# A change to a kernel

A Trainium2 kernel in raw Bass. Each change is traced through the code before it is run; then its result is given, and at the end why.

## The inputs

From the reference program:

~~~python
D_MODEL = 1024
BATCH = 1
SEQ = 1024
DEPTH = 1
ML_WIDTH = D_MODEL // 2
ML_HEADS = 4
ML_HEAD_DIM = ML_WIDTH // ML_HEADS
ML_CHUNK = 128
G_WIDTH = D_MODEL // 4
G_HEADS = 4
G_HEAD_DIM = G_WIDTH // G_HEADS
G_CHUNK = 128
C_WIDTH = D_MODEL // 4
C_GROUPS = 4
CONV_WIDTH = 31
MIX_WIDTH = ML_WIDTH + G_WIDTH + C_WIDTH
P_IN = 4 * ML_WIDTH + 2 * ML_HEADS + 2 * G_WIDTH + 2 * C_WIDTH
N_EXPERTS = 16
N_GROUPS = 4
EXPERTS_PER_GROUP = N_EXPERTS // N_GROUPS
TOP_K = 2
D_EXPERT = D_MODEL // 2
DEEPNORM_ALPHA = (2.0 * DEPTH) ** 0.25
DEEPNORM_BETA = (8.0 * DEPTH) ** -0.25
LN_EPS = 1e-5
kernel_name = "hybrid_mlstm_gmlp_conv_groupmoe_deepnorm"
~~~

The reference program's inputs, by name, type and shape:

~~~text
x: float32 [1, 1024, 1024]
w_in: float32 [1, 1024, 3080]
b_in: float32 [1, 3080]
mlstm_norm_w: float32 [1, 512]
gmlp_norm_w: float32 [1, 256]
gmlp_norm_b: float32 [1, 256]
gmlp_ws: float32 [1, 4, 128, 128]
gmlp_bs: float32 [1, 4, 128]
conv_w: float32 [1, 31, 256]
conv_b: float32 [1, 256]
conv_norm_w: float32 [1, 256]
conv_norm_b: float32 [1, 256]
w_out: float32 [1, 1024, 1024]
ln1_w: float32 [1, 1024]
ln1_b: float32 [1, 1024]
router_w: float32 [1024, 16]
router_b: float32 [16]
w_gate: float32 [1, 16, 1024, 512]
w_up: float32 [1, 16, 1024, 512]
w_down: float32 [1, 16, 512, 1024]
ln2_w: float32 [1, 1024]
ln2_b: float32 [1, 1024]
~~~

## The kernel

This version passes the check below. Parts that the changes do not touch are left out, as marked.

~~~python
from contextlib import ExitStack
import concourse.bass as bass
import numpy as np
from concourse import mybir
F32 = mybir.dt.float32
F32R = mybir.dt.float32r
I32 = mybir.dt.int32
BF16 = mybir.dt.bfloat16
ALU = mybir.AluOpType
AF = mybir.ActivationFunctionType
AX = mybir.AxisListType
P = 128
D = 1024
SEQ = 1024
KC = D // P
T = SEQ // P
# ... lines 17 to 23 left out
NE = 16
# ... lines 25 to 28 left out
ALPHA = 2.0 ** 0.25
LN_EPS = 1e-5
ML_EPS = 1e-6
# ... lines 32 to 45 stand in the diff
PRIMED = 1
class Chunk:
    def __init__(self, c, n, r):
        self.c, self.n, self.r, self.b = c, n, r, n % 2
    def plus(self, d):
        n = self.n + d
        return Chunk(self.c + d, n, self.r + (n // 2 - self.n // 2))
def chunk_steps(eng, step, own=None):
# ... lines 54 to 68 left out
class Links:
    def __init__(self, eng, sem, name):
        self.eng, self.sem, self.n = eng, sem, 0
# ... lines 72 to 74 left out
    def done(self, ins):
        self.n += 1
        ins.then_inc(self.sem, 1)
        return self.base + self.n
    def link(self, ins):
        self.eng.wait_ge(self.sem, self.done(ins))
# ... lines 81 to 85 left out
def hybrid_kernel(nc, x, w_in, b_in, mlstm_norm_w, gmlp_norm_w, gmlp_norm_b, gmlp_ws, gmlp_bs,
# ... lines 87 to 89 left out
    with ctx:
        def sb(name, shape, dt=F32):
            return ctx.enter_context(nc.sbuf_tensor(name, shape, dt))
        def sem(name):
            return ctx.enter_context(nc.semaphore(name))
        def dram(name, shape, dt=F32):
            return nc.dram_tensor(name, shape, dt, kind="Internal").ap()
        x_tiles = x[0].rearrange("(t p) n -> t p n", p=P)
        out_tiles = out[0].rearrange("(t p) n -> t p n", p=P)
        win_v = w_in[0].rearrange("(p k) n -> p k n", k=KC)
        wout_v = w_out[0].rearrange("(k p) n -> k p n", p=P)
        gate_v = w_gate[0].rearrange("e (p k) n -> e p k n", k=KC)
        up_v = w_up[0].rearrange("e (p k) n -> e p k n", k=KC)
        down_v = w_down[0].rearrange("e (a p f) n -> e p a f n", a=2, p=P)
        k_dram = dram("k_scratch", (SEQ, MLW))
        v_dram = dram("v_scratch", (SEQ, MLW))
        og_dram = dram("og_scratch", (SEQ, MLW))
# ... lines 107 to 114 stand in the diff
        xT = WR[:, 0:16384].rearrange("p (h k n) -> p h k n", h=2, k=KC)
        wc = WR[:, 16384:24576].rearrange("p (h k n) -> p h k n", h=2, k=KC)
        wo = xT
        wg = wc
        wu = WR[:, 0:8192].rearrange("p (h k n) -> p h k n", h=2, k=KC)
        wd = WR[:, 8192:16384].rearrange("p (h k n) -> p h k n", h=2, k=FC)
        arena = sb("arena", [P, 12352 + 2048])
        stage = arena[:, 0:12288].rearrange("p (s n) -> p s n", s=UNITS)
        cpad = arena[:, 8192:8192 + 2 * 1056].rearrange("p (f n) -> p f n", f=2)
# ... lines 124 to 128 left out
        used = {"a": 0, "b": 0, "c": 0, "d": 0}
        def at(phase, *shape):
            n = int(np.prod(shape))
            o = used[phase]
            used[phase] = o + n
            assert used[phase] <= NF, (phase, used[phase])
            v = work[:, o:o + n]
            if len(shape) == 2:
                v = v.rearrange("p (a b) -> p a b", a=shape[0])
            elif len(shape) == 3:
                v = v.rearrange("p (a b c) -> p a b c", a=shape[0], b=shape[1])
            return v
        ident = sb("ident", [P, P])
        tri = sb("tri", [P, P])
        ones = sb("ones", [P, P])
        small = sb("small", [P, SMALL])
        small_used = [0]
        def sm(*shape):
            n = int(np.prod(shape))
            o = small_used[0]
            small_used[0] = o + n
            assert o + n <= SMALL, o + n
            v = small[:, o:o + n]
            if len(shape) == 2:
                v = v.rearrange("p (a b) -> p a b", a=shape[0])
            elif len(shape) == 3:
                v = v.rearrange("p (a b c) -> p a b c", a=shape[0], b=shape[1])
            return v
# ... lines 157 to 166 left out
        gatew = sm(2, T)
        st_a = sm(T, 6)
        mv_a = sm(T, 2)
        rs_a = sm(T)
        st_b = sm(HEADS, 6)
        mv_b = sm(HEADS, 2)
        rs_b = sm(HEADS)
        den = sm(HEADS)
        st_c = sm(2, 6)
        mv_c = sm(2)
# ... lines 177 to 192 stand in the diff
        mlw = at("a", MLW)
        gnw = at("a", 2, GW)
        wsT = at("a", HEADS, P)
# ... lines 196 to 227 left out
        x1s, x1T = rows[:, 1], rows[:, 2]
# ... lines 229 to 231 left out
        mx = at("c", T)
        whole = arena[:, 12352:14400].bitcast(BF16)
        hot_lo = whole[:, 0:2 * T * P].rearrange("p (i n) -> p i n", n=P)
        hot_hi = whole[:, 2 * T * P:2 * T * (P + 64)].rearrange("p (i n) -> p i n", n=64)
# ... lines 236 to 243 left out
        partf = at("c", 2, 2, T)
        hot_tile = at("c", 2 * T, 32)
# ... lines 246 to 257 stand in the diff
        def by_rows(v):
            return v.partition_broadcast(P)
        bias_loads = [(b_tm[:, i, 0:w], by_rows(b_in[0, c:c + w])) for i, (c, w) in
                       enumerate(((C_GATE, 2 * HEADS + GW), (C_GV, GW), (C_K, MLW), (C_V, MLW), (C_O, MLW)))]
# ... lines 262 to 271 left out
        st_full = [sem(f"stage{i}_loaded") for i in range(UNITS)]
        small_in, bias_in = sem("small_loaded"), sem("first_bias_loaded")
        made = sem("constants_made")
        xt_ready, xt_hi, xt_lo = sem("x_transposed"), sem("x_hi"), sem("x_lo")
        w_hi, w_lo, w_free = sem("weights_hi"), sem("weights_lo"), sem("weights_used")
        proj_done, proj_read = sem("projected"), sem("projection_read")
        act_done = sem("projection_activated")
        og_ready = sem("output_gate_ready")
        ev_out = [sem(f"spill{i}_stored") for i in range(4)]
        dve_own, act_own = sem("dve_own"), sem("act_own")
        ws_ready, ws_read = sem("ws_transposed"), sem("ws_copied")
        gv_stats, gv_rstd, z_ready, z_mixed, hb_ready, hb_out = (
            sem(n) for n in ("gv_stats", "gv_rstd", "z_ready", "z_mixed", "hb_ready", "hb_stored"))
        g_ln, g_logf, g_sums, g_u, g_uT, g_cm, g_back, g_m, g_bc, g_w, g_we, g_wk, g_nmT, g_nm, nm_out = (
            sem(n) for n in ("gate_log", "logf_ready", "gate_sums", "gate_u", "gate_u_transposed",
                             "cummax_ready", "cummax_back", "m_ready", "m_broadcast", "gate_args", "gate_weights",
                             "state_weights", "negM_transposed", "negM_rows", "negM_stored"))
        cv_sum, cv_mid, cv_sq, cv_var, cv_rstd, cv_norm, cv_done = (
            sem(n) for n in ("conv_sums", "conv_centred", "conv_squares", "conv_variance", "conv_rstd",
# ... lines 291 to 297 stand in the diff
            sem(n) for n in ("k_transposed", "kT_copied", "negM_masked", "decays_ready", "scores_ready",
                             "weighted_scores_ready", "numerators_ready", "inter_scaled", "numerators_summed",
                             "weighted_v_ready", "state_products_ready", "state_updated"))
        h_stats, h_std, ha_ready, hT_ps, xr_hi, xr_lo, y_half = (
            sem(n) for n in ("head_stats", "head_deviation", "ha_ready", "h_transposed", "h_hi", "h_lo", "out_projected"))
        r_stats, r_std, x1_ready, x1_out, x1T_ps, x1T_sb, lg_ps, lg_read = (
            sem(n) for n in ("ln1_stats", "ln1_deviation", "x1_ready", "x1_stored", "x1_transposed", "x1T_copied",
                             "logits_ready", "logits_read"))
        ln1_in, ln2_in = sem("ln1_rows_loaded"), sem("ln2_rows_loaded")
        rt_exp, dispatch_ready, rank_ps, hot_ready, tok_ps, tok_ready = (
            sem(n) for n in ("router_exp", "dispatch_ready", "ranks_ready", "one_hots_ready", "tokens_summed", "tokens_ready"))
# ... lines 309 to 321 stand in the diff
            eng.wait_ge(signal, count)
            eng.sem_inc(waits_passed, 1)
# ... lines 324 to 348 left out
        def each_tile(eng, regs, body, own=None):
            g_reg, low, high = (eng.alloc_register(f"{regs}_{n}") for n in ("tile", "counts", "later_counts"))
            eng.reg_mov(g_reg, 0)
            for i, reg in enumerate((low, high)):
                eng.reg_mov(reg, eng.value_load(ntiles[0:1, i:i + 1], min_val=0, max_val=WORD))
            if own:
                own.settle()
            def one(e, last, more):
                if own:
                    own.settle()
                body(e, eng.snap(g_reg, min_val=0, max_val=TILES_MAX - 1), last, more)
                if own:
                    own.settle()
                eng.reg_add(g_reg, g_reg, 1)
            def expert(e, more):
                extra = eng.snap(eng.snap(low) & (T - 1), min_val=0, max_val=T - 1)
                eng.reg_mov(low, (eng.snap(low) >> 3) + ((eng.snap(high) & (T - 1)) << 21))
                eng.reg_mov(high, eng.snap(high) >> 3)
                with eng.If(extra > 0):
                    with eng.Fori(0, extra):
                        one(e, False, more)
                one(e, True, more)
            with eng.Fori(0, NE - 1) as i:
                expert(eng.snap(i, min_val=0, max_val=NE - 2), True)
            expert(NE - 1, False)
            if own:
                own.settle()
            return eng.snap(g_reg, min_val=NE, max_val=TILES_MAX)
        def load_unit(sp, e, u):
            sp.dma_start(unit_slot(u), unit_source(e, u)).then_inc(st_full[u], 16)
        def sp_experts(sp):
            sp.wait_ge(hT_ps, T)
# ... lines 381 to 387 stand in the diff
                e = sp.snap(i, min_val=1, max_val=NE - 1)
# ... lines 389 to 420 stand in the diff
                    pool.wait_ge(xe_in, 16 * j)
                pool.tensor_copy(tok1, tok[:, bass.ds(j, 1)]).then_inc(idx_ready, 1)
                if not first:
                    pool.wait_ge(xeT_ps, j)
                if first:
                    pool.wait_ge(idx_ready, 1)
                else:
# ... lines 428 to 457 stand in the diff
            flat = disp.rearrange("p t e -> p (t e)")
            pe.matmul(bank(0)[:, 0:n], stri, flat, start=True, stop=False)
# ... lines 460 to 478 left out
            def body(e, g, last_tile, more):
                pe.wait_ge(xe_lo, g + 1)
                for k in range(KC):
                    if k % 2 == 0:
                        pe.wait_ge(xw_lo, e * UNITS + k // 2 + 1)
                    for i, (hx, hw) in enumerate(PASSES):
                        last = pe.matmul(bank(0), XR[:, hx, k, :], wg[:, hw, k, :], start=(k == 0 and i == 0), stop=(k == KC - 1 and i == 2))
                    if last_tile and k % 2 == 1 and k < KC - 1:
                        last.then_inc(xw_used, 1)
                last.then_inc(gate_ps, 1)
                for a in range(2):
                    for k in range(KC):
                        if a == 0 and k % 2 == 0:
                            pe.wait_ge(xw_lo, e * UNITS + 4 + k // 2 + 1)
                        if a == 1 and k == KC // 2:
                            transpose_hidden(g, 0)
                        for i, (hx, hw) in enumerate(PASSES):
                            last = pe.matmul(bank(up_bank[a])[:, 0:DH2], XR[:, hx, k, :], wu[:, hw, k, a * DH2:(a + 1) * DH2],
                                             start=(k == 0 and i == 0), stop=(k == KC - 1 and i == 2))
                        if a == 1 and last_tile and k % 2 == 1 and k < KC - 1:
                            last.then_inc(xw_used, 1)
                    last.then_inc(up_ps, 1)
                transpose_rows(g + 1)
                transpose_hidden(g, 1)
                pe.wait_ge(y_sb, PRIMED + g)
                for f in range(FC):
                    if f % 2 == 0:
                        pe.wait_ge(hr_lo, 2 * g + f // 2 + 1)
                    pe.wait_ge(xw_lo, e * UNITS + 8 + f + 1)
                    for i, (hx, hw) in enumerate(PASSES):
                        for half in range(2):
                            last = pe.matmul(bank(2 + half), HR[:, hx, f, :], wd[:, hw, f, half * 512:half * 512 + 512],
                                             start=(f == 0 and i == 0), stop=(f == FC - 1 and i == 2))
# ... lines 512 to 517 stand in the diff
            act.wait_ge(lg_read, PRIMED + T)
            act.activation(rt[:, 0], logits, AF.Exp, scale=-1.0).then_inc(rt_exp, 1)
            def split_hi(e, u, before):
# ... lines 521 to 523 left out
                act.activation(unit_split(u, 0), unit_slot(u), AF.Copy).then_inc(xw_hi, 1)
# ... lines 525 to 527 left out
            def rows_hi(j):
                act.wait_ge(xeT_ps, j + 1)
                act.activation(XR[:, 0], psum[:, 4:6, :].rearrange("p a (k n) -> p (a k) n", n=P), AF.Copy).then_inc(xe_hi, 1)
# ... lines 531 to 533 left out
            def hidden_hi(g, a):
                act.wait_ge(hidT_ps, 2 * g + a + 1)
                act.activation(HR[:, 0, 2 * a:2 * a + 2], bank(hidT_bank[a])[:, 0:DH2].rearrange("p (f n) -> p f n", f=2), AF.Copy).then_inc(hr_hi, 1)
            def body(e, g, last_tile, more):
                def split(*units):
                    if last_tile and more:
                        for u in units:
                            split_hi(e + 1, u, (e, g))
                act.wait_ge(gate_ps, g + 1)
                act.activation(sil, bank(0), AF.Silu).then_inc(sil_sb, 1)
                split(0, 1)
                hidden_hi(g, 0)
                split(2)
                hidden_hi(g, 1)
                split(3)
                act.wait_ge(up_ps, 2 * g + 2)
                rows_hi(g + 1)
# ... lines 551 to 573 stand in the diff
            def grp(v):
                return v.rearrange("p t (g e) -> p (t g) e", g=NG)
            def over(v, n):
                return v.unsqueeze(2).to_broadcast([P, T, n])
            dve.tensor_copy(ones_bf, ones[:, :])
            dve.tensor_tensor(stri, tri[:, :], ident[:, :], ALU.subtract)
# ... lines 580 to 607 left out
            dve.tensor_tensor(disp, rtv(3), rtv(4), ALU.add).then_inc(dispatch_ready, 1)
# ... lines 609 to 620 left out
            own.link(dve.tensor_copy(sloti[:, :, :], slot))
            own.link(dve.tensor_scalar(parts[:, 0], sloti[:, :, :], P - 1, None, ALU.bitwise_and))
            own.link(dve.tensor_scalar(parts[:, 1], sloti[:, :, :], 7, None, ALU.logical_shift_right))
            own.link(dve.tensor_copy(partf, parts[:, :, :, :]))
            dve.tensor_tensor(hot_lo, i_lo.unsqueeze(1).to_broadcast([P, 2 * T, P]),
                              partf[:, 0].rearrange("p a t -> p (a t)").unsqueeze(2).to_broadcast([P, 2 * T, P]), ALU.is_equal)
            own.link(dve.tensor_tensor(hot_tile, i_lo[:, 0:32].unsqueeze(1).to_broadcast([P, 2 * T, 32]),
# ... lines 628 to 634 stand in the diff
            own.link(dve.tensor_reduce(packed_sum, packing, AX.X, ALU.add))
            dve.tensor_copy(ntiles[0:1, 0:2], packed_sum)
            dve.tensor_scalar(ntiles[0:1, 2:3], cnt[0:1, 3, NE - 1:NE], 1.0 / P, None, ALU.mult)
# ... lines 638 to 647 stand in the diff
            def rows_lo(j):
# ... lines 649 to 655 stand in the diff
                split_lo(0, u)
            def hidden(g, a):
                half = slice(a * DH2, (a + 1) * DH2)
                dve.wait_ge(up_ps, 2 * g + a + 1)
                dve.wait_ge(sil_sb, g + 1)
                dve.tensor_tensor(hid[:, half], sil[:, half], bank(up_bank[a])[:, 0:DH2], ALU.mult).then_inc(hid_sb, 1)
            def hidden_lo(g, a):
                dve.wait_ge(hr_hi, 2 * g + a + 1)
                dve.tensor_tensor(HR[:, 1, 2 * a:2 * a + 2], bank(hidT_bank[a])[:, 0:DH2].rearrange("p (f n) -> p f n", f=2),
                                  HR[:, 0, 2 * a:2 * a + 2].bitcast(F32), ALU.subtract).then_inc(hr_lo, 1)
            def body(e, g, last_tile, more):
                def split(*units):
                    if last_tile and more:
                        for u in units:
                            split_lo(e + 1, u)
                hidden(g, 0)
                split(0)
                hidden_lo(g, 0)
                hidden(g, 1)
                split(1)
                hidden_lo(g, 1)
                split(2, 3)
# ... lines 678 to 708 stand in the diff
                sp.dma_start(stage[:, t, :], x_tiles[t]).then_inc(st_full[t], 16)
            load_x_tile(0)
            n = 0
# ... lines 712 to 721 left out
                    for t in range(1, T):
                        load_x_tile(t)
            for k in range(KC):
# ... lines 725 to 730 stand in the diff
                sp.dma_start(kin[b], k_dram[rng, :].rearrange("p (h n) -> p h n", h=HEADS)).then_inc(kq_in[b], 16)
                sp.dma_start(qin[b], q_dram[:, :, rng]).then_inc(kq_in[b], 16)
                sp.dma_start(vau[b][:, :, 0:DH], v_dram[rng, :].rearrange("p (h n) -> p h n", h=HEADS)).then_inc(v_in[b], 16)
            def load_nm(ch):
                sp.dma_start(nm[ch.b], nm_dram[bass.ds(ch.c * HEADS, HEADS), :].partition_broadcast(P)).then_inc(nm_in[ch.b], 16)
            def load_og_hb(ch):
                b, rng = ch.b, bass.ds(ch.c * P, P)
                sp.dma_start(hbin[b], hb_dram[rng, :]).then_inc(og_hb_in[b], 16)
                sp.dma_start(og[b], og_dram[rng, :].rearrange("p (h n) -> p h n", h=HEADS)).then_inc(og_hb_in[b], 16)
            def load_x(ch):
# ... lines 741 to 747 stand in the diff
                    sp.wait_ge(ii_ps, ch.c + 1)
                    load_nm(ahead)
# ... lines 750 to 758 left out
            first = Chunk(0, 0, 0)
# ... lines 760 to 773 left out
            for i, v in enumerate((ln1_w, ln1_b)):
                sp.dma_start(ln1[:, i, :], v[0].partition_broadcast(P)).then_inc(ln1_in, 16)
            sp.dma_start(rw, router_w.rearrange("(p k) e -> p k e", k=KC)).then_inc(ln1_in, 16)
            chunk_steps(sp, step)
            sp_experts(sp)
        @block.gpsimd
        def _(pool):
            own = Links(pool, sem("pool_own"), "pool_links")
            for s in (lg_read, x1_out, x1T_ps, lg_ps, y_sb, y_out):
                pool.sem_inc(s, PRIMED)
            pool.memset(ones[:, :], 1.0)
            own.link(pool.memset(ident[:, :], 0.0))
            pool.affine_select(out=ident[:, :], in_=ident[:, :], compare_op=ALU.not_equal, fill=1.0, base=0,
                               pattern=[[-1, P]], channel_multiplier=1).then_inc(made, 1)
            pool.affine_select(out=tri[:, :], in_=ones[:, :], compare_op=ALU.is_ge, fill=0.0, base=0,
                               pattern=[[1, P]], channel_multiplier=-1).then_inc(made, 1)
            for i in range(NE // 2):
                pool.memset(place[:, i:i + 1], float(T ** i))
            pool.iota(i_lo, pattern=[[1, P]], base=0, channel_multiplier=0, allow_small_or_imprecise_dtypes=True)
# ... lines 793 to 796 left out
            for dst, src in small_loads:
                pool.dma_start(dst, src).then_inc(small_in, 16)
            pool.wait_ge(small_in, 16 * SMALL_LOADS)
            pool.affine_select(out=wsl, in_=wsl, compare_op=ALU.is_ge, fill=0.0, base=0,
                               pattern=[[0, HEADS], [-1, P]], channel_multiplier=1).then_inc(made, 1)
            def mask(ch):
                v = nm[ch.b]
                pool.wait_ge(nm_in[ch.b], 16 * ch.r + 16)
                pool.tensor_tensor(v, v, nmask.unsqueeze(1).to_broadcast([P, HEADS, P]), ALU.add).then_inc(nm_masked, 1)
            def weigh_v(ch):
# ... lines 807 to 810 left out
                pool.tensor_tensor(vw, vau[b], w4[:, 0, bass.ds(ch.c * HEADS, HEADS)].unsqueeze(2).to_broadcast([P, HEADS, DH + 1]),
                                   ALU.mult).then_inc(vw_sb, 1)
# ... lines 813 to 853 left out
        def _(pe):
            pe.wait_ge(made, 2)
# ... lines 856 to 888 left out
            pe.wait_ge(made, 3)
# ... lines 890 to 896 left out
            pe.matmul(bank(5)[:, NC_:2 * NC_], ones[:, :], gt[:, 2, :], start=True, stop=True).then_inc(g_sums, 1)
# ... lines 898 to 913 left out
            pe.matmul(bank(5)[:, 64:64 + 2 * NC_], ones[0:1, :], grow[0:1, 1:3, :], start=True, stop=True).then_inc(g_bc, 1)
# ... lines 915 to 944 left out
            def numerators(ch):
# ... lines 946 to 952 left out
                if ch.n >= 2:
                    pe.wait_ge(lg_read, PRIMED + c - 2)
# ... lines 955 to 981 left out
            def transpose_x1(ch):
                pe.wait_ge(ln1_in, 48)
# ... lines 984 to 986 left out
                else:
                    pe.wait_ge(num_sb, T)
                    pe.wait_ge(lg_read, PRIMED + ch.c)
                for k in range(KC):
                    last = pe.transpose(psum[:, 2 + k // 4, (k % 4) * P:(k % 4 + 1) * P], x1s[:, k:D:KC], ident[:, :])
                last.then_inc(x1T_ps, 1)
            def route(ch):
# ... lines 994 to 996 left out
                last.then_inc(lg_ps, 1)
# ... lines 998 to 1037 left out
        def _(act):
            own = Links(act, act_own, "act_links")
            def x_hi(t):
                act.wait_ge(xt_ready, t + 1)
                b = 4 + 2 * (t % 2)
                act.activation(xT[:, 0, :, t * P:(t + 1) * P], psum[:, b:b + 2, :].rearrange("p a (k n) -> p (a k) n", n=P),
                               AF.Copy).then_inc(xt_hi, 1)
# ... lines 1045 to 1116 left out
            def scale_inter(ch):
# ... lines 1118 to 1120 left out
                for h in range(HEADS):
                    o = (h % 2) * (DH + 1)
                    last = act.activation(num[:, h, :], psum[:, 4 + h // 2, o:o + DH + 1], AF.Copy,
                                          scale=w4[:, 2, bass.ds(ch.c * HEADS + h, 1)])
                last.then_inc(inter_sb, 1)
            def deviation(dst, var, eps, stats, count, signal):
                act.wait_ge(stats, count)
                act.activation(dst, var, AF.Sqrt, bias=eps).then_inc(signal, 1)
            def copy_x1T(ch):
                act.wait_ge(x1T_ps, PRIMED + ch.c + 1)
                act.wait_ge(lg_ps, PRIMED + ch.c)
                act.activation(x1T, psum[:, 2:4, :].rearrange("p a n -> p (a n)"), AF.Copy).then_inc(x1T_sb, 1)
            def split_h(ch):
# ... lines 1134 to 1139 left out
                act.activation(hi[:, 6:8, :], acc[:, :, bass.ds(ch.c * P, P)], AF.Copy).then_inc(xr_hi, 1)
# ... lines 1141 to 1174 left out
        def _(dve):
            own = Links(dve, dve_own, "dve_links")
            own.link(dve.memset(gT[:, 2, :], 0.0))
            def x_lo(t):
                dve.wait_ge(xt_hi, t + 1)
                b = 4 + 2 * (t % 2)
                dve.tensor_tensor(xT[:, 1, :, t * P:(t + 1) * P], psum[:, b:b + 2, :].rearrange("p a (k n) -> p (a k) n", n=P),
                                  xT[:, 0, :, t * P:(t + 1) * P].bitcast(F32), ALU.subtract).then_inc(xt_lo, 1)
            def split_lo(g, u):
                n, width = 4 * g + u, GROUPS[g][1]
                dve.wait_ge(w_hi, n + 1)
                dve.tensor_tensor(wc[:, 1, 2 * u:2 * u + 2, 0:width],
                                  staged_unit(n)[:, 0:2 * width].rearrange("p (k n) -> p k n", k=2),
                                  wc[:, 0, 2 * u:2 * u + 2, 0:width].bitcast(F32), ALU.subtract).then_inc(w_lo, 1)
# ... lines 1189 to 1198 left out
            for g in range(2):
                for t in range(T):
# ... lines 1201 to 1211 left out
                    dve.tensor_tensor(ev[:, t % 2, 0:GW], bank(t % 4)[:, o:o + GW], b_tm[:, g, o:o + GW], ALU.add).then_inc(proj_read, 1)
                    if g == 0 and t + 2 < T:
                        x_lo(t + 2)
                    if g == 1 and t == 3:
                        dve.wait_ge(g_ln, 1)
                        dve.scalar_tensor_tensor(tab(2), f_pre, 0.0, tab(1), ALU.min, ALU.subtract).then_inc(g_logf, 1)
# ... lines 1218 to 1228 left out
            def gate_sums():
# ... lines 1230 to 1233 left out
                dve.tensor_tensor(gt[:, 6, :], gt[:, 4, :], uS, ALU.add).then_inc(g_u, 1)
            for j in range(JOBS):
# ... lines 1236 to 1241 left out
                if f >= 2:
                    dve.tensor_scalar(acc[:, f - 2, half * 512:half * 512 + 512], bank(j % 4), bq_fm[:, 4 + f:5 + f], None,
                                      ALU.add).then_inc(proj_read, 1)
                else:
                    dve.wait_ge(act_done, 2 * T + 4)
                    dve.scalar_tensor_tensor(cpad[:, f, TAPS - 1 + half * 512:TAPS - 1 + half * 512 + 512], bank(j % 4),
                                             bq_fm[:, 4 + f:5 + f], acc[:, f, half * 512:half * 512 + 512],
                                             ALU.add, ALU.mult).then_inc(proj_read, 1)
# ... lines 1250 to 1263 left out
            def z_norm():
# ... lines 1265 to 1269 left out
                dve.tensor_tensor(gvs, gvs, gnw[:, 1:2, :].to_broadcast([P, T, GW]), ALU.add).then_inc(z_ready, 1)
# ... lines 1271 to 1284 left out
            def mix_z(h):
                dve.wait_ge(z_mixed, h + 1)
                v = ug[:, :, h * GHD:(h + 1) * GHD]
                dve.scalar_tensor_tensor(v, bank((4, 6, 7, 4)[h]).rearrange("p (t n) -> p t n", t=T), bs_col[:, h:h + 1], v,
                                         ALU.add, ALU.mult).then_inc(hb_ready, 1)
            def gate_args():
# ... lines 1291 to 1298 left out
                dve.tensor_scalar(gt[:, 0, :], gt[:, 7, :], -1.0, None, ALU.mult).then_inc(g_w, 1)
            def weigh_og(j):
                s = j % 4
                dve.wait_ge(act_done, 2 * T + 4 + j + 1)
                dve.tensor_tensor(ev[:, s, :], ev[:, s, :], mlw, ALU.mult).then_inc(og_ready, 1)
            cvr = gvs.rearrange("p t n -> p (t n)").rearrange("p (f n) -> p f n", f=2)
            s, taps = 0, 1
            for g in range(3, 7):
                for j in range(JOBS):
# ... lines 1308 to 1314 left out
                    if g == 3:
                        dve.tensor_scalar(ev[:, s % 4, :], bank(j % 4), bq_fm[:, j // 2:j // 2 + 1], None, ALU.add).then_inc(proj_read, 1)
                    else:
                        dve.tensor_tensor(ev[:, s % 4, :], bank(j % 4), b_tm[:, g - 2, :], ALU.add).then_inc(proj_read, 1)
                    s += 1
                    for _ in range(2 if j % 2 else 1):
                        if taps < TAPS:
                            dve.wait_ge(dve_own, tapped)
                            tapped = tap(taps)
                            taps += 1
                            if taps == TAPS:
                                dve.wait_ge(dve_own, tapped)
                                dve.sem_inc(taps_done, 1)
# ... lines 1328 to 1339 left out
                    if g == 6 and j == 3:
                        dve.wait_ge(g_we, 1)
                        dve.tensor_scalar(w4[:, 0, :], w4[:, 0, :], KSCALE, None, ALU.mult).then_inc(g_wk, 1)
# ... lines 1343 to 1357 left out
            def split_wout(ks):
                for k in ks:
                    dve.wait_ge(w_hi, 28 + k + 1)
                    dve.tensor_tensor(wo[:, 1, k, :], staged_unit(28 + k), wo[:, 0, k, :].bitcast(F32), ALU.subtract).then_inc(w_lo, 1)
            def weigh_scores(ch):
# ... lines 1363 to 1365 left out
                dve.scalar_tensor_tensor(v, bank(1).rearrange("p (h n) -> p h n", h=HEADS), KSCALE, v, ALU.mult, ALU.mult).then_inc(pt_sb, 1)
            def residual1(ch, half):
# ... lines 1368 to 1370 left out
                dve.scalar_tensor_tensor(v, v, ALPHA, bank(6 + half), ALU.mult, ALU.add).then_inc(y_summed, 1)
            def statistics1(ch):
# ... lines 1373 to 1375 left out
                wait_apart(dve, dve_own, own.done(last))
                dve.bn_aggr(mv_c, st_c).then_inc(r_stats, 1)
            def norm1(ch):
                v = xin[ch.b]
                dve.wait_ge(r_std, ch.c + 1)
                own.link(dve.reciprocal(rs_c, rs_c))
                own.link(dve.tensor_scalar(v, v, mv_c[:, 0:1], rs_c, ALU.subtract, ALU.mult))
            def scale1(ch):
# ... lines 1384 to 1390 stand in the diff
                dve.wait_ge(inter_sb, ch.c + 1)
                for i in range(2):
                    v = num[:, 2 * i:2 * i + 2, :]
                    last = dve.tensor_tensor(v, psum[:, 2 + i, 0:2 * (DH + 1)].rearrange("p (h n) -> p h n", h=2), v, ALU.add)
# ... lines 1395 to 1402 left out
            def divide(ch):
# ... lines 1404 to 1413 left out
                wait_apart(dve, dve_own, own.done(last))
# ... lines 1415 to 1417 left out
            def finish_h(ch):
# ... lines 1419 to 1424 left out
                dve.tensor_tensor(ha, ha, og[ch.b], ALU.mult).then_inc(ha_ready, 1)
            def read_logits(ch):
                dve.wait_ge(lg_ps, PRIMED + ch.c + 1)
                dve.tensor_copy(logits[:, bass.ds(ch.c, 1), :], bank(2)[:, 0:NE].unsqueeze(1)).then_inc(lg_read, 1)
            def split_h(ch):
                xr = XRb[ch.b]
# ... lines 1431 to 1487 left out
~~~

## The check

Each version is built for the chip and then run in the instruction-level simulator with its race detector on. The run must end, and the outputs must be finite and agree with the reference within bounds. A version can fail by a data race, a semaphore race, a deadlock, NaN or inf, wrong values, a read of memory that it has not written, or a refusal by the build. The simulator fills memory that was never written with NaN and refuses most reads of bytes that still belong to an earlier tile.

## Change 1, to the kernel above

~~~diff
--- before.py
+++ after.py
@@ -32,14 +32,13 @@
 KSCALE = DH ** -0.5
 NEG = -1.0e30
 TILES_MAX = (2 * SEQ + NE * (P - 1)) // P
-SMALL = 1136
+SMALL = 1160
 UNITS = 12
 C_Q, C_K, C_V, C_O, C_GATE = 0, MLW, 2 * MLW, 3 * MLW, 4 * MLW
 C_GU = C_GATE + 2 * HEADS
 C_GV = C_GU + GW
 C_CA = C_GV + GW
 GROUPS = [(C_GATE, 2 * HEADS + GW), (C_GV, GW), (C_CA, 2 * CW), (C_Q, MLW), (C_K, MLW), (C_V, MLW), (C_O, MLW)]
-SETS = 5
 JOBS = 8
 DH2 = DE // 2
 PASSES = ((0, 0), (1, 0), (0, 1))
@@ -107,8 +106,8 @@
         hb_dram = dram("hb_scratch", (SEQ, GW))
         q_dram = dram("q_scratch", (P, HEADS, SEQ))
         nm_dram = dram("nm_scratch", (T * HEADS, P))
-        x1_dram = dram("x1_scratch", (SEQ, D))
-        y_dram = dram("y_scratch", ((TILES_MAX + 1) * P, D))
+        x1_dram = dram("x1_scratch", (P + SEQ, D))
+        acc_dram = dram("sum_scratch", (P + SEQ, D))
         WR = sb("split_weights", [P, 24576], F32R)
         XR = sb("split_rows", [P, 2, KC, P], F32R)
         HR = sb("split_hidden", [P, 2, FC, P], F32R)
@@ -177,16 +176,18 @@
         rs_c = sm(1)
         mv_f = sm(T, 2)
         rs_f = sm(T)
-        shift_f = sm(T)
+        gate_slot = sm(32)
         rb = sm(NE)
         i_lo = sm(P)
         i_desc = sm(NE)
         i_thr = sm(T - 1)
         i_tok = sm(1)
         tok1 = sb("tile_tokens", [P, 1], I32)[:, :]
+        tok_out = sb("tile_sums", [P, 1], I32)[:, :]
         parts = sb("slot_parts", [P, 2, 2, T], I32)
         sloti = sb("slot_index", [P, 2, T], I32)
         tok = sb("token_index", [P, 32], I32)
+        tok_sums = sb("sum_index", [P, 32], I32)
         ntiles = sb("extra_tiles", [1, 3], I32)
         place = sm(NE // 2)
         b_tm = at("a", 5, 512)
@@ -246,12 +247,17 @@
         tok_sum = at("c", 64)
         packing = at("c", 2, NE // 2)[0:1]
         packed_sum = at("c", 2)[0:1]
+        gate_rest = at("c", 2 * T)
+        gate_sum = at("c", 96)
+        unused = at("c", 32)
+        gate_parts = at("c", 24).bitcast(BF16).rearrange("p (i n) -> p i n", i=3)
+        hot_gate = at("c", 48 * T * 2).bitcast(BF16).rearrange("p (i n) -> p i n", n=96)
+        used["d"] = 3072
         sil = at("d", DE)
         hid = at("d", DE)
         xe = at("d", D)
         ys = at("d", D)
         ln2 = at("d", 2, D)
-        last_rows = at("d", D)
         psum = ctx.enter_context(nc.psum_tensor("banks", [P, 8, 512], F32))
         def bank(i):
             return psum[:, i, :]
@@ -291,7 +297,7 @@
                              "conv_normed", "conv_branch_done"))
         kq_in, v_in, nm_in, og_hb_in, x_in = (
             [sem(f"{n}_loaded{b}") for b in range(2)] for n in ("kq", "v", "negM", "gate_hb", "x"))
-        fin_std, fin_norm = sem("ln2_deviation"), sem("ln2_normed")
+        fin_std = sem("ln2_deviation")
         y_summed, taps_done = sem("out_projection_summed"), sem("taps_done")
         ones_col = sem("value_ones_column")
         kT_ps, kT_sb, nm_masked, e_sb, st_ps, pt_sb, ii_ps, inter_sb, num_sb, vw_sb, state_ps, c_sb = (
@@ -309,13 +315,15 @@
         xw_hi, xw_lo, xw_used = sem("expert_hi"), sem("expert_lo"), sem("expert_units_used")
         idx_ready, xe_in, xeT_ps, xe_hi, xe_lo = (
             sem(n) for n in ("tile_tokens_ready", "rows_gathered", "rows_transposed", "rows_hi", "rows_lo"))
-        y_fill = sem("unused_rows_filled")
+        rows_filled = sem("unused_rows_filled")
+        gate_hot_ready, gate_sums_ps, gates_ready, sum_index_ready, out_idx_ready, acc_done = (
+            sem(n) for n in ("gate_one_hots_ready", "slot_gates_summed", "slot_gates_ready", "sum_index_ready",
+                             "tile_sums_ready", "sums_complete"))
         gate_ps, up_ps, sil_sb, hid_sb, hidT_ps, hr_hi, hr_lo, y_ps, y_sb, y_out = (
             sem(n) for n in ("gate_ready", "up_ready", "silu_ready", "hidden_ready", "hidden_transposed", "hidden_hi",
                              "hidden_lo", "down_ready", "down_copied", "down_stored"))
-        x1_back, y_in, stored = ([sem(f"{n}{i}") for i in range(SETS)] for n in ("x1_reloaded", "expert_rows_gathered", "stored"))
-        x1_scaled, fin_stats, fin_rstd, scaled_ready, out_ready = (
-            sem(n) for n in ("x1_scaled", "ln2_stats", "ln2_rstd", "ln2_scaled", "result_ready"))
+        acc_in = [sem(f"sums_loaded{i}") for i in range(T)]
+        fin_stats, out_ready, stored = (sem(n) for n in ("ln2_stats", "result_ready", "stored"))
         block = ctx.enter_context(nc.Block())
         waits_passed = sem("waits_passed")
         def wait_apart(eng, signal, count):
@@ -381,7 +389,7 @@
             for u in range(8):
                 load_unit(sp, 0, u)
             sp.wait_ge(lg_ps, PRIMED + T)
-            sp.wait_ge(x1_out, PRIMED + 16 * T)
+            sp.wait_ge(x1_out, PRIMED + 32 * T)
             for u in range(8, UNITS):
                 load_unit(sp, 0, u)
             with sp.Fori(1, NE) as i:
@@ -389,32 +397,16 @@
                 for u in range(UNITS):
                     sp.wait_ge(xw_lo, UNITS * (e - 1) + u + 1)
                     load_unit(sp, e, u)
-            sp.wait_ge(tok_ready, 1)
-            tiles = sp.value_load(ntiles[0:1, 2:3], min_val=NE, max_val=TILES_MAX)
-            filled = sp.alloc_register("filled")
-            sp.reg_mov(filled, 0)
-            with sp.Fori(tiles, TILES_MAX + 1) as i:
-                j = sp.snap(i, min_val=NE, max_val=TILES_MAX)
-                sp.dma_start(y_dram[bass.ds(j * P, P), :].rearrange("p (k n) -> p k n", k=KC),
-                             ones[:, :].unsqueeze(1).to_broadcast([P, KC, P])).then_inc(y_fill, 16)
-                sp.reg_add(filled, filled, 16)
-            def reload_x1(t):
-                sp.dma_start(final(t, 2), x1_dram[t * P:(t + 1) * P, :]).then_inc(x1_back[t % SETS], 16)
             sp.wait_ge(xw_lo, UNITS * NE)
-            for t in range(SETS):
-                reload_x1(t)
+            sp.wait_ge(acc_done, 1)
             for t in range(T):
-                if t == T - 1:
-                    sp.wait_ge(y_fill, sp.snap(filled))
+                sp.dma_start(final(t), acc_dram[P + t * P:P + (t + 1) * P, :]).then_inc(acc_in[t], 16)
+            for t in range(T):
                 sp.wait_ge(out_ready, t + 1)
-                sp.dma_start(out_tiles[t], final(t, 0)).then_inc(stored[t % SETS], 16)
-                if t + SETS < T:
-                    reload_x1(t + SETS)
-            for i in range(SETS):
-                sp.wait_ge(stored[i], 16 * len(range(i, T, SETS)))
-        def final(t, i):
-            n = 3 * (t % SETS) + i
-            return arena[:, n * D:(n + 1) * D] if n < 14 else last_rows
+                sp.dma_start(out_tiles[t], final(t)).then_inc(stored, 16)
+            sp.wait_ge(stored, 16 * T)
+        def final(t):
+            return arena[:, t * D:(t + 1) * D]
         def pool_experts(pool, own):
             def gather(j, first=False):
                 if not first:
@@ -428,30 +420,28 @@
                     wait_apart(pool, idx_ready, j + 1)
                 pool.indirect_dma_start(out=xe, out_offset=None, in_=x1_dram,
                                         in_offset=bass.IndirectOffsetOnAxis(ap=tok1, axis=0)).then_inc(xe_in, 16)
-            pool.wait_ge(x1_out, PRIMED + 16 * T)
+            def add_rows(g):
+                pool.wait_ge(y_out, PRIMED + 16 * g)
+                pool.tensor_copy(tok_out, tok_sums[:, bass.ds(g, 1)]).then_inc(out_idx_ready, 1)
+                pool.wait_ge(y_sb, PRIMED + g + 1)
+                wait_apart(pool, out_idx_ready, g + 1)
+                pool.indirect_dma_start(out=acc_dram, out_offset=bass.IndirectOffsetOnAxis(ap=tok_out, axis=0), in_=ys,
+                                        in_offset=None, compute_op=ALU.add).then_inc(y_out, 16)
+            def body(e, g, last, more):
+                gather(g + 1)
+                add_rows(g)
+            pool.wait_ge(x1_out, PRIMED + 32 * T)
+            pool.wait_ge(rows_filled, 32)
             pool.wait_ge(tok_ready, 1)
             gather(0, True)
-            total = each_tile(pool, "pool", lambda e, g, last, more: gather(g + 1))
+            for i, src in enumerate((ln2_w[0], ln2_b[0])):
+                pool.dma_start(ln2[:, i, :], src.partition_broadcast(P)).then_inc(ln2_in, 16)
+            pool.wait_ge(sum_index_ready, 1)
+            total = each_tile(pool, "pool", body)
             pool.wait_ge(xe_in, total * 16 + 16)
             wait_apart(pool, xeT_ps, total + 1)
-            for i, src in enumerate((ln2_w[0], ln2_b[0])):
-                pool.dma_start(ln2[:, i, :], src.partition_broadcast(P)).then_inc(ln2_in, 16)
-            pool.wait_ge(xw_lo, UNITS * NE)
             wait_apart(pool, y_out, PRIMED + total * 16)
-            def fetch(t):
-                if t >= SETS:
-                    pool.wait_ge(stored[t % SETS], 16)
-                for i in range(2):
-                    pool.indirect_dma_start(out=final(t, i), out_offset=None, in_=y_dram,
-                                            in_offset=bass.IndirectOffsetOnAxis(ap=sloti[:, i, t:t + 1], axis=0)).then_inc(y_in[t % SETS], 16)
-            for t in range(3):
-                fetch(t)
-            pool.wait_ge(ln2_in, 32)
-            for t in range(T):
-                if t + 3 < T:
-                    fetch(t + 3)
-                pool.wait_ge(scaled_ready, t + 1)
-                pool.tensor_tensor(final(t, 0), final(t, 0), ln2[:, 1, :], ALU.add).then_inc(out_ready, 1)
+            pool.sem_inc(acc_done, 1)
         def pe_experts(pe):
             pe.wait_ge(dispatch_ready, 1)
             n = T * NE
@@ -512,6 +502,10 @@
                     if last_tile and f < FC - 1:
                         last.then_inc(xw_used, 1)
                 last.then_inc(y_ps, 1)
+            pe.wait_ge(gate_hot_ready, 1)
+            for i in range(2 * T):
+                last = pe.matmul(bank(3)[:, 0:96], hot_lo[:, i, :], hot_gate[:, i, :], start=(i == 0), stop=(i == 2 * T - 1))
+            last.then_inc(gate_sums_ps, 1)
             transpose_rows(0)
             each_tile(pe, "pe", body)
         def act_experts(act, own):
@@ -551,23 +545,14 @@
                 split(4, 5, 6, 7)
                 act.wait_ge(y_ps, g + 1)
                 act.wait_ge(y_out, PRIMED + g * 16)
-                act.activation(ys, psum[:, 2:4, :].rearrange("p a n -> p (a n)"), AF.Copy).then_inc(y_sb, 1)
-                act.wait_ge(y_sb, PRIMED + g + 1)
-                act.dma_start(y_dram[bass.ds(g * P, P), :], ys).then_inc(y_out, 16)
+                act.activation(ys, psum[:, 2:4, :].rearrange("p a n -> p (a n)"), AF.Copy,
+                               scale=gate_slot[:, bass.ds(g, 1)]).then_inc(y_sb, 1)
                 split(8, 9, 10, 11)
+            act.wait_ge(gates_ready, 1)
             each_tile(act, "act", body, own)
-            def scale_x1(t):
-                act.wait_ge(x1_back[t % SETS], 16 * (t // SETS + 1))
-                act.activation(final(t, 2), final(t, 2), AF.Copy, scale=ALPHA).then_inc(x1_scaled, 1)
-            scale_x1(0)
-            scale_x1(1)
             for t in range(T):
                 act.wait_ge(fin_stats, t + 1)
-                act.activation(rs_f[:, t:t + 1], mv_f[:, t, 1:2], AF.Sqrt, bias=LN_EPS).then_inc(fin_std, 1)
-                if t + 2 < T:
-                    scale_x1(t + 2)
-                act.wait_ge(fin_rstd, t + 1)
-                act.activation(final(t, 1), final(t, 2), AF.Identity, scale=rs_f[:, t:t + 1], bias=shift_f[:, t:t + 1]).then_inc(fin_norm, 1)
+                act.activation(rs_f[:, t:t + 1], mv_f[:, t, 1:2], AF.Sqrt, bias=LN_EPS / ALPHA ** 2).then_inc(fin_std, 1)
         def dve_experts(dve, own):
             def rtv(i):
                 return rt[:, i]
@@ -628,7 +613,7 @@
                                        partf[:, 1].rearrange("p a t -> p (a t)").unsqueeze(2).to_broadcast([P, 2 * T, 32]), ALU.is_equal))
             dve.tensor_scalar(hot_hi[:, :, 0:32], hot_tile, i_tok, None, ALU.mult)
             for i in range(2):
-                last = dve.tensor_tensor(hot_hi[:, i * T:(i + 1) * T, 32:64], hot_tile[:, i * T:(i + 1) * T, :], over(i_lo[:, 0:T], 32), ALU.mult)
+                last = dve.tensor_tensor(hot_hi[:, i * T:(i + 1) * T, 32:64], hot_tile[:, i * T:(i + 1) * T, :], over(i_lo[:, 1:T + 1], 32), ALU.mult)
             last.then_inc(hot_ready, 1)
             own.link(dve.tensor_tensor(packing, cnt[0:1, 1, :].rearrange("p (a e) -> p a e", a=2),
                                        place[0:1].unsqueeze(1).to_broadcast([1, 2, NE // 2]), ALU.mult))
@@ -638,10 +623,21 @@
             dve.wait_ge(tok_ps, 1)
             own.link(dve.tensor_copy(tok_sum, bank(2)[:, 0:64]))
             dve.scalar_tensor_tensor(tok[:, :], tok_sum[:, 32:64], float(P), tok_sum[:, 0:32], ALU.mult, ALU.add).then_inc(tok_ready, 1)
+            own.link(dve.tensor_scalar(unused, tok[:, :], 0.0, i_tok, ALU.is_equal, ALU.mult))
+            dve.tensor_tensor(tok_sums[:, :], tok[:, :], unused, ALU.add).then_inc(sum_index_ready, 1)
             of_both(gatew, 0)
             own.link(dve.tensor_tensor(mx, gatew[:, 0, :], gatew[:, 1, :], ALU.add))
             own.link(dve.reciprocal(mx, mx))
-            own.link(dve.tensor_tensor(gatew, gatew, mx.unsqueeze(1).to_broadcast([P, 2, T]), ALU.mult))
+            own.link(dve.scalar_tensor_tensor(gatew, gatew, 1.0 / ALPHA, mx.unsqueeze(1).to_broadcast([P, 2, T]), ALU.mult, ALU.mult))
+            gflat2 = gatew.rearrange("p a t -> p (a t)")
+            own.link(dve.tensor_copy(gate_parts[:, 0], gflat2))
+            own.link(dve.tensor_tensor(gate_rest, gflat2, gate_parts[:, 0], ALU.subtract))
+            own.link(dve.tensor_copy(gate_parts[:, 1], gate_rest))
+            own.link(dve.tensor_tensor(gate_parts[:, 2], gate_rest, gate_parts[:, 1], ALU.subtract))
+            for i in range(3):
+                last = dve.tensor_tensor(hot_gate[:, :, i * 32:(i + 1) * 32], hot_tile,
+                                         gate_parts[:, i].unsqueeze(2).to_broadcast([P, 2 * T, 32]), ALU.mult)
+            last.then_inc(gate_hot_ready, 1)
             def split_lo(e, u):
                 dve.wait_ge(xw_hi, e * UNITS + u + 1)
                 dve.tensor_tensor(unit_split(u, 1), unit_slot(u), unit_split(u, 0).bitcast(F32), ALU.subtract).then_inc(xw_lo, 1)
@@ -649,7 +645,13 @@
                 dve.wait_ge(xe_hi, j + 1)
                 dve.tensor_tensor(XR[:, 1], psum[:, 4:6, :].rearrange("p a (k n) -> p (a k) n", n=P), XR[:, 0].bitcast(F32),
                                   ALU.subtract).then_inc(xe_lo, 1)
-            for u in range(6):
+            for u in range(2):
+                split_lo(0, u)
+            dve.wait_ge(gate_sums_ps, 1)
+            own.link(dve.tensor_copy(gate_sum, bank(3)[:, 0:96]))
+            own.link(dve.tensor_tensor(gate_sum[:, 32:64], gate_sum[:, 32:64], gate_sum[:, 64:96], ALU.add))
+            dve.tensor_tensor(gate_slot, gate_sum[:, 0:32], gate_sum[:, 32:64], ALU.add).then_inc(gates_ready, 1)
+            for u in range(2, 6):
                 split_lo(0, u)
             rows_lo(0)
             for u in range(6, UNITS):
@@ -678,31 +680,24 @@
                 rows_lo(g + 1)
                 split(4, 5, 6, 7, 8, 9, 10, 11)
             each_tile(dve, "dve", body, own)
-            def gated(t, i):
-                xr = final(t, 2)
-                return dve.scalar_tensor_tensor(xr, final(t, i), gatew[:, i, t:t + 1], xr, ALU.mult, ALU.add)
-            for t in range(T + 1):
-                if t < T:
-                    dve.wait_ge(x1_scaled, t + 1)
-                    dve.wait_ge(y_in[t % SETS], 32 * (t // SETS + 1))
-                    first = own.done(gated(t, 0))
+            def finish(t):
+                r = rs_f[:, t:t + 1]
+                dve.wait_ge(fin_std, t + 1)
+                own.link(dve.reciprocal(r, r))
+                dve.scalar_tensor_tensor(final(t), final(t), r, ln2[:, 1, :], ALU.mult, ALU.add).then_inc(out_ready, 1)
+            dve.wait_ge(ln2_in, 32)
+            for t in range(T):
+                dve.wait_ge(acc_in[t], 16)
+                for i in range(2):
+                    last = dve.bn_stats(st_c[:, i, :], final(t)[:, i * 512:(i + 1) * 512])
+                wait_apart(dve, dve_own, own.done(last))
+                aggregated = own.done(dve.bn_aggr(mv_f[:, t, :], st_c))
+                dve.wait_ge(dve_own, aggregated)
+                dve.sem_inc(fin_stats, 1)
+                own.link(dve.scalar_tensor_tensor(final(t), final(t), mv_f[:, t, 0:1], ln2[:, 0, :], ALU.subtract, ALU.mult))
                 if t > 0:
-                    r = rs_f[:, t - 1:t]
-                    dve.wait_ge(fin_std, t)
-                    own.link(dve.reciprocal(r, r))
-                    dve.scalar_tensor_tensor(shift_f[:, t - 1:t], mv_f[:, t - 1, 0:1], -1.0, r, ALU.mult, ALU.mult).then_inc(fin_rstd, 1)
-                if t < T:
-                    dve.wait_ge(dve_own, first)
-                    own.link(gated(t, 1))
-                    for i in range(2):
-                        last = dve.bn_stats(st_c[:, i, :], final(t, 2)[:, i * 512:(i + 1) * 512])
-                    wait_apart(dve, dve_own, own.done(last))
-                    dve.bn_aggr(mv_f[:, t, :], st_c).then_inc(fin_stats, 1)
-                if t == 1:
-                    dve.wait_ge(ln2_in, 32)
-                if t > 0:
-                    dve.wait_ge(fin_norm, t)
-                    dve.tensor_tensor(final(t - 1, 0), final(t - 1, 1), ln2[:, 0, :], ALU.mult).then_inc(scaled_ready, 1)
+                    finish(t - 1)
+            finish(T - 1)
         @block.sync
         def _(sp):
             def load_x_tile(t):
@@ -725,6 +720,10 @@
                 sp.wait_ge(w_lo, n - 8 + 1)
                 sp.dma_start(staged_unit(n), wout_v[k]).then_inc(st_full[n % 8], 16)
                 n += 1
+            sp.wait_ge(made, 3)
+            for rows_out in (x1_dram, acc_dram):
+                sp.dma_start(rows_out[0:P, :].rearrange("p (k n) -> p k n", k=KC),
+                             ones[:, :].unsqueeze(1).to_broadcast([P, KC, P])).then_inc(rows_filled, 16)
             def load_kqv(ch):
                 c, b = ch.c, ch.b
                 rng = bass.ds(c * P, P)
@@ -741,7 +740,8 @@
                 sp.dma_start(xin[ch.b], x[0][bass.ds(ch.c * P, P), :]).then_inc(x_in[ch.b], 16)
             def store_x1(ch):
                 sp.wait_ge(x1_ready, ch.c + 1)
-                sp.dma_start(x1_dram[bass.ds(ch.c * P, P), :], x1s).then_inc(x1_out, 16)
+                for rows_out in (x1_dram, acc_dram):
+                    sp.dma_start(rows_out[bass.ds(P + ch.c * P, P), :], x1s).then_inc(x1_out, 16)
             def step(ch):
                 ahead = ch.plus(2)
                 if ahead.n < T:
@@ -1384,7 +1384,7 @@
                 v = xin[ch.b]
                 dve.wait_ge(ln1_in, 48)
                 own.link(dve.tensor_tensor(v, v, ln1[:, 0, :], ALU.mult))
-                dve.wait_ge(x1_out, PRIMED + 16 * ch.c)
+                dve.wait_ge(x1_out, PRIMED + 32 * ch.c)
                 dve.wait_ge(x1T_ps, PRIMED + ch.c)
                 dve.tensor_tensor(x1s, v, ln1[:, 1, :], ALU.add).then_inc(x1_ready, 1)
             def sum_numerators(ch):
~~~

### Trace

1. Hunks in order.
 - Constants: `SMALL` goes from 1136 to 1160; `SETS` is removed.
 - DRAM: `x1_dram` and the new `acc_dram` have 1152 rows; `y_dram` is removed.
 - Small and index buffers: `shift_f` is removed; `gate_slot` (32), `tok_out` and `tok_sums` are added.
 - Phase c gains `gate_rest`, `gate_sum`, `unused`, `gate_parts` and `hot_gate`. Phase d starts at 3072 and loses `last_rows`.
 - Semaphores: `rows_filled`, six gate and index signals, `acc_in[8]` and a single `stored`.
 - SP: row filling moves early, x1 is stored twice, and the tail is rewritten.
 - Pool: `add_rows` accumulates `ys` into `acc_dram`; the ln2 loads move early.
 - PE: sixteen matmuls into bank 3.
 - ACT: `ys` is scaled by `gate_slot`; its store is removed.
 - DVE: token index plus one tile, `tok_sums`, gate splitting, `gate_slot` and a new final norm.
 - `x1_out` waits use 32 per chunk.

2. Space. `small` loses 8 and gains 32: 1136 + 24 = 1160, which matches the constant. Phase d sums to 3072 + 512 + 512 + 1024 + 1024 + 2048 = 8192. `NF` and most of phase c stand in lines left out, so neither the assert nor the c/d overlap can be formed. `hot_gate` holds 768 words = 1536 bf16 = 16·96, and `gate_parts` 24 words = 48 = 3·16. `final(7)` ends at 8192 of the 14400 arena columns, below `whole` at 12352. Semaphores: 22 old ones give way to 18.

3. Do indices stay in bounds? The factor is now `i_lo[:, 1:T + 1]`, values 1 to 8, so a used slot holds 128·(t+1)+p, from 128 to 1151, inside 1152 rows. An unused slot holds 0 and gathers row 0. Rows 0 to 127 are filled with ones by SP after `made` reaches 3, and the pool waits `rows_filled` at 32 = 2·16 before `gather(0, True)`. `TILES_MAX` is (2048 + 2032)//128 = 31, so `gather(31)` still fits 32 columns.

4. Can one accumulating DMA name a row twice? `tok_sums` adds the partition number where `tok` is 0, so unused slots go to distinct rows below 128. Used slots of one expert tile are distinct tokens. The Trainium skill's DMA page states that duplicate destination indices in one accumulating DMA lose addends; none arise here. Between DMAs, `pool.wait_ge(y_out, PRIMED + 16 * g)` holds: g=0 needs 1 (primed), g=1 needs 17, g=30 needs 481.

5. The `add_rows` handshake. ACT waits `y_ps` g+1 and `y_out` PRIMED+16g, writes `ys`, then raises `y_sb` to g+2. The pool waits `PRIMED + g + 1` = g+2, and also `out_idx_ready` g+1 after copying `tok_out`. Rewriting `tok_out` at g+1 follows completion of DMA g. For a cycle: gather(g+1) needs `xeT_ps` ≥ g+1, which transpose_rows(g) gave in the body before, or ahead of the loop for g=0; of the pool's work transpose_rows(g+1) itself waits only for that gather. The pool then blocks on `y_sb` for g, which needs nothing later from the pool. There is no cycle on trips 0, 1 or the last.

6. `x1_out`: each chunk now stores twice, 32 increments. `scale1` waits PRIMED+32c, and SP and pool wait PRIMED+256. The printed waits agree.

7. Bank 3 gate sums. PE waits `gate_hot_ready`; earlier ACT reads of bank 3 in `copy_x1T` came before the logits that DVE read. DVE reads bank 3 after `gate_sums_ps` and links that copy. PE's first down matmul into bank 3 waits `hr_lo` 1, raised by DVE after that link. `gate_slot` is read by ACT behind `gates_ready`; the form `AF.Copy` with a dynamic `[P, 1]` scale already stands in `scale_inter`. PE → DVE → ACT contains no circular wait, since DVE needs only units 0 and 1 of `xw_hi` first.

8. Gate arithmetic. The parts are bf16(g), bf16 of the rest, and the remainder, each step under `own.link`; the `hot_gate` loop reads them after the third link. Dividing the gates by ALPHA and the epsilon by ALPHA² makes LN(x1 + y/ALPHA) equal the former LN(ALPHA·x1 + y). Values agree.

9. The new DVE index lines, read as a queue:
 `dve.scalar_tensor_tensor(tok[:, :], ...).then_inc(tok_ready, 1)`
 `own.link(dve.tensor_scalar(unused, tok[:, :], 0.0, i_tok, ALU.is_equal, ALU.mult))`
 `dve.tensor_tensor(tok_sums[:, :], tok[:, :], unused, ALU.add)`
 The first writes all 32 columns of `tok`; the second reads those 128 bytes per partition next on the same engine. Is there a wait between? `tok_ready` is raised by the first, but DVE does not wait on it. `link` is `self.eng.wait_ge(self.sem, self.done(ins))`: its argument, the reading instruction, is already issued when the wait is placed, so the wait stands after the read. The preceding `own.link(dve.tensor_copy(tok_sum, ...))` covers the write of `tok_sum`, not the later write of `tok`. Nothing orders write before read.

10. Does in-order issue suffice? The Trainium skill's Vector page states that the drain between operations does not make a same-engine read-after-write safe without a semaphore, and reports stale tail columns measured that way. The surrounding code follows that rule: `tok_sum` is linked before `tok`, `packing` before `packed_sum`, and `gate_rest` before its use. Formerly the instruction after the `tok` write was `of_both(gatew, 0)`, with no printed read of `tok`, so no wait was needed there. The pair in step 9 is an unordered write and read of `tok`, on every schedule.

11. Final norm. Statistics are separated by `wait_apart`, `bn_aggr` is waited on before `fin_stats`, and the centring is linked. `finish(t-1)` waits `fin_std` t, links the reciprocal, then scales in place and raises `out_ready`. SP loads `final(t)` behind `xw_lo` 192 and `acc_done`. `stored` is waited on once, at 128. These hold.

12. `ln2` is now written after `gather(0)`. The pool has passed `x1_out` and `tok_ready` by then, so the chunk stage is over; the exact overlap with phase c rests on lines left out.

13. Weighing. The accumulate protocol, bank 3 and the tail close on printed waits. The one certain fault is the read of `tok` into `unused` directly behind its own write, met once after routing and before any expert tile. The race detector should report it first, as a data race on SBUF within the Vector queue. Remaining doubt lies with `NF` and with the phase c extent.

Verdict before the run: it fails with a data race (chance of passing: 9 in 100).

### Result

The version failed with a data race.

~~~text
RaceCondition: Single-core race (core 0)
READ(token_index) without proper synchronization with prior op WRITE(token_index) which is DVE instruction #599, but this READ is only synchronized with DVE instructions through #598.
Prior Instruction I-6231 : DVE TensorScalarPtr wait:S[dve_own]>=R[DVE_tmp_6228] out=[dt.int32@token_index_set:[[32, 128], [1, 32]]] in=[dt.float32@work_set+1928:[[9130, 128], [1, 32]], 128, dt.float32@work_set+1896:[[9130, 128], [1, 32]]] op0=AluOpType.mult reverse0=False op1=AluOpType.add reverse1=False apply_transpose=False is_tensor_scalar_addr=False is_scalar_tensor_tensor=True is_tensor_tensor_scan=False negate_second_output=False  update:S[tokens_ready]++1
Current Instruction I-6232 : DVE TensorScalarPtr out=[dt.float32@work_set+2090:[[9130, 128], [1, 32]]] in=[dt.int32@token_index_set:[[32, 128], [1, 32]], 0, dt.float32@small_set+750:[[1160, 128], [1, 1]]] op0=AluOpType.is_equal reverse0=False op1=AluOpType.mult reverse1=False apply_transpose=False is_tensor_scalar_addr=False is_scalar_tensor_tensor=False is_tensor_tensor_scan=False negate_second_output=False  update:S[dve_own]++1
~~~

## Trying a fix

Step 9 found it: DVE #599, I-6231, writes `tok` (`token_index`), and I-6232 reads it into `unused`, synchronised only through #598. A repair can put a wait on `tok_ready`, which that write already raises, before the read; `tok_sums` is then covered too.

~~~diff
--- before.py
+++ after.py
@@ -624,4 +624,5 @@
             own.link(dve.tensor_copy(tok_sum, bank(2)[:, 0:64]))
             dve.scalar_tensor_tensor(tok[:, :], tok_sum[:, 32:64], float(P), tok_sum[:, 0:32], ALU.mult, ALU.add).then_inc(tok_ready, 1)
+            dve.wait_ge(tok_ready, 1)
             own.link(dve.tensor_scalar(unused, tok[:, :], 0.0, i_tok, ALU.is_equal, ALU.mult))
             dve.tensor_tensor(tok_sums[:, :], tok[:, :], unused, ALU.add).then_inc(sum_index_ready, 1)
~~~

The write of `tok` raises `tok_ready` to 1 on completion, so both later reads of `tok` follow it. The wait needs nothing beyond an instruction already issued, so it adds no cycle, and it changes no count or space. From the offsets 1896 and 2090 in the message, phase c ends at 2914, below 3072. What remains is a hidden fault in the early `ln2` load or the accumulating DMAs; passing is more likely than not. Chance of passing: 77 in 100.

The patched version stopped with an error in the simulator.

~~~text
RuntimeError: Attempt to update semaphore #234 down_stored in software dma but it must start at 0 and instead its value is 1
~~~

### A second try, on top of the first

The first cause was right and its patch held: no race on `token_index` is reported, and a fault it hid now shows. Semaphore #234, `down_stored`, is `y_out`. The priming loop on Pool adds `PRIMED`, 1, to it, and the simulator demands that a semaphore updated by a software DMA start at 0. Previously ACT issued the store that raised it; the change moved that increment to `pool.indirect_dma_start` in `add_rows`, a software DMA. So `y_out` must stay unprimed, with its counts falling by 1. Dropping `PRIMED` alone would leave waits for 0 at tile 0, which the kernel elsewhere avoids. Pool can instead wait for `16 * g + 16` after each add and then raise a primed semaphore of its own, `rows_added`, for ACT's reuse of `ys`. `xe_in` and `ln2_in` are not in the priming loop.

~~~diff
--- before.py
+++ after.py
@@ -324,4 +324,5 @@
                              "hidden_lo", "down_ready", "down_copied", "down_stored"))
         acc_in = [sem(f"sums_loaded{i}") for i in range(T)]
+        rows_added = sem("rows_added")
         fin_stats, out_ready, stored = (sem(n) for n in ("ln2_stats", "result_ready", "stored"))
         block = ctx.enter_context(nc.Block())
@@ -422,5 +423,4 @@
                                         in_offset=bass.IndirectOffsetOnAxis(ap=tok1, axis=0)).then_inc(xe_in, 16)
             def add_rows(g):
-                pool.wait_ge(y_out, PRIMED + 16 * g)
                 pool.tensor_copy(tok_out, tok_sums[:, bass.ds(g, 1)]).then_inc(out_idx_ready, 1)
                 pool.wait_ge(y_sb, PRIMED + g + 1)
@@ -428,4 +428,6 @@
                 pool.indirect_dma_start(out=acc_dram, out_offset=bass.IndirectOffsetOnAxis(ap=tok_out, axis=0), in_=ys,
                                         in_offset=None, compute_op=ALU.add).then_inc(y_out, 16)
+                pool.wait_ge(y_out, 16 * g + 16)
+                pool.sem_inc(rows_added, 1)
             def body(e, g, last, more):
                 gather(g + 1)
@@ -441,5 +443,5 @@
             pool.wait_ge(xe_in, total * 16 + 16)
             wait_apart(pool, xeT_ps, total + 1)
-            wait_apart(pool, y_out, PRIMED + total * 16)
+            wait_apart(pool, y_out, total * 16)
             pool.sem_inc(acc_done, 1)
         def pe_experts(pe):
@@ -545,5 +547,5 @@
                 split(4, 5, 6, 7)
                 act.wait_ge(y_ps, g + 1)
-                act.wait_ge(y_out, PRIMED + g * 16)
+                act.wait_ge(rows_added, PRIMED + g)
                 act.activation(ys, psum[:, 2:4, :].rearrange("p a n -> p (a n)"), AF.Copy,
                                scale=gate_slot[:, bass.ds(g, 1)]).then_inc(y_sb, 1)
@@ -781,5 +783,5 @@
         def _(pool):
             own = Links(pool, sem("pool_own"), "pool_links")
-            for s in (lg_read, x1_out, x1T_ps, lg_ps, y_sb, y_out):
+            for s in (lg_read, x1_out, x1T_ps, lg_ps, y_sb, rows_added):
                 pool.sem_inc(s, PRIMED)
             pool.memset(ones[:, :], 1.0)
~~~

`y_out` now starts at 0 and only the adding DMAs raise it. Before tile g+1, Pool has waited for DMA g, which frees `tok_out`; `rows_added` at `PRIMED + g` frees `ys` for ACT. The next gather now stands behind that DMA, but the DMA needs only ACT's finished tile g, so there is no cycle. One semaphore is added where the change had freed four. A later fault in the accumulation or final norm may still be hidden. Chance of passing: 76 in 100.

The patched version passed the check.

The patched version passed, so both faults are gone and no further one shows; it was not run on a chip. The patch cures them but adds more order than needed: the wait for `16 * g + 16` closes each `add_rows(g)`, so `gather(g + 2)` is issued only after add DMA g completes. That overlap is given up. `x1_out`, still primed, is raised by SP's stores, not by a software DMA.

## Why change 1 failed

Two rules decide the case. The message itself asks for synchronisation of a read with the prior write on its own engine: `link` issues its instruction first and waits afterwards, so it cannot order that instruction's operands. Before the change no printed DVE line read `tok` after its write, and Pool reads it behind `tok_ready`.

The second rule is the simulator's for a semaphore that a software DMA raises, and the Trainium skill's DMA page has it too, for any DMA: a semaphore for DMA is dedicated to it and must be 0 at its first DMA use. Before the change `y_out` was primed as well, but ACT's store raised it, a hardware DMA, which the check let pass, although the page's line names no kind of DMA.

A chip could be harmed by the first fault: if the read found stale values in `tok`, `unused` would be wrong, and with it rows in `tok_sums` (this kernel was not run on a chip).

The trace in hindsight. Steps 9 and 10 decided the first fault: they see that `link` waits only after its own instruction, and apply the Vector rule.

The second fault was missed. Step 4 counts "g=0 needs 1 (primed)" correctly, but does not ask whether a semaphore that a software DMA raises may be primed. Step 13 is therefore false where it calls the read of `tok` "the one certain fault". The printed waits of the accumulate protocol do order its DMAs, but its semaphore started at 1, which the simulator refuses.

Step 8 is false in one count: "the `hot_gate` loop reads them after the third link". Four links of the split precede that loop: part 0, `gate_rest`, part 1, part 2. The conclusion stands.

Steps 2, 12 and 13 left the phase extents open. The first message gives the offset of `unused`, 2090; adding 32, 24 and 768 ends phase c at 2914, below 3072. Step 7 rests partly on left-out lines for earlier users of bank 3; the patched version passed with those lines unchanged.

To carry over. When a change adds a Vector instruction that reads what an earlier Vector instruction wrote, check that a wait before the read covers the writer's completion: a helper that waits after issuing orders what follows it, not the instruction that it issues. When a change moves a DMA to another engine, check also how its semaphore starts: one that a software DMA raises must be 0 at its first use, so it cannot be primed with a `sem_inc`, as `y_out` was here.
